# A change to a kernel

A Trainium2 kernel in Tile for eight cores. Each change is traced through the code before it is run; then its result is given, and at the end why.

## The inputs

From the reference program:

~~~python
D_MODEL = 1024
BATCH = 1
SEQ = 256
DEPTH = 1
DEC_BATCH = 1
DEC_SEQ = 2048
PAST_LEN = 256
GRID_W = 64
N_HEADS_A = 8
HEAD_DIM = 64
W_A = N_HEADS_A * HEAD_DIM
W_B = 512
CONV_K = 31
CONV_PAD = CONV_K // 2
WIN_R_MAX = 8
WIN_C = 16
EPS = 1e-6
PROJ_SPLITS = (W_A, 2 * W_A, 3 * W_A, 4 * W_A, 4 * W_A + 2 * W_B, 4 * W_A + 3 * W_B)
D_IN = 4 * W_A + 3 * W_B + 2 * D_MODEL
kernel_name = "gated_natten_conformer_prefix_diffusion"
_drawn_inputs = setup_float32
def setup_float32(seed: int = 0) -> dict:
    key = jax.random.key(0)
    ks = jax.random.split(key, 20)
    n = jax.random.normal
    f32 = jnp.float32
    return {
        "x_prompt": n(ks[0], (BATCH, SEQ, D_MODEL), f32),
        "x_sample": n(ks[1], (DEC_BATCH, DEC_SEQ, D_MODEL), f32),
        "cache_k": n(ks[2], (DEC_BATCH, DEPTH, PAST_LEN, N_HEADS_A, HEAD_DIM), f32),
        "cache_v": n(ks[3], (DEC_BATCH, DEPTH, PAST_LEN, N_HEADS_A, HEAD_DIM), f32),
        "c": n(ks[4], (DEC_BATCH, D_MODEL), f32),
        "c_ctx": n(ks[5], (D_MODEL,), f32),
        "rms_g": 1.0 + 0.1 * n(ks[6], (DEPTH, D_MODEL), f32),
        "w_ada": 0.5 * D_MODEL ** -0.5 * n(ks[7], (DEPTH, D_MODEL, 3 * D_MODEL), f32),
        "b_ada": 0.01 * n(ks[8], (DEPTH, 3 * D_MODEL), f32),
        "w_in": D_MODEL ** -0.5 * n(ks[9], (DEPTH, D_MODEL, D_IN), f32),
        "b_in": 0.01 * n(ks[10], (DEPTH, D_IN), f32),
        "rel_bias": 0.1 * n(ks[11], (DEPTH, N_HEADS_A, 2 * WIN_R_MAX - 1, 2 * WIN_C - 1), f32),
        "dw_w": CONV_K ** -0.5 * n(ks[12], (DEPTH, CONV_K, W_B), f32),
        "dw_b": 0.01 * n(ks[13], (DEPTH, W_B), f32),
        "ln_g": 1.0 + 0.1 * n(ks[14], (DEPTH, W_B), f32),
        "ln_b": 0.01 * n(ks[15], (DEPTH, W_B), f32),
        "w_proj_a": W_A ** -0.5 * n(ks[16], (DEPTH, W_A, D_MODEL), f32),
        "w_proj_b": W_B ** -0.5 * n(ks[17], (DEPTH, W_B, D_MODEL), f32),
        "w_out": D_MODEL ** -0.5 * n(ks[18], (DEPTH, D_MODEL, D_MODEL), f32),
        "final_g": 1.0 + 0.1 * n(ks[19], (D_MODEL,), f32),
    }
def setup_float32(seed=0):
    import zlib
    import numpy as np
    out = dict(_drawn_inputs(seed))
    spreads = {}
    factors = {'cache_k': 8.0,
     'cache_v': 7.398,
     'b_ada': 4.474,
     'b_in': 6.309,
     'rel_bias': 64.0,
     'dw_b': 8.0,
     'ln_g': 7.644,
     'ln_b': 64.0}
    for name, (base, spread) in spreads.items():
        noise = np.random.default_rng([zlib.crc32(name.encode()), seed]).standard_normal(out[name].shape)
        drawn = base * np.exp(spread * noise) if base else spread * noise
        out[name] = __import__('jax').numpy.asarray(drawn.astype(out[name].dtype))
    for name, factor in factors.items():
        out[name] = (out[name] * factor).astype(out[name].dtype)
    return out
def setup_inputs():
    return {k: jnp.asarray(v).astype(jnp.bfloat16) for k, v in setup_float32(0).items()}
~~~

## The kernel

This version passes the check below. Parts that the changes do not touch are left out, as marked.

~~~python
import concourse.bass as bass
import concourse.tile as tile
from concourse import mybir
from concourse.expressions_rust import smax, smin
from concourse.replica_groups import get_cc_xor_peer_info
BF = mybir.dt.bfloat16
F32 = mybir.dt.float32
I32 = mybir.dt.int32
AF = mybir.ActivationFunctionType
OP = mybir.AluOpType
AX = mybir.AxisListType
ALL = ("core_a", "core_b", "hbm")
GROUPS = [list(range(8))]
NEG = -1.0e30
EPS = 1e-6
KW = (0, 8, 24, 32)
def input_shard_spec():
    return {
        "w_ada": (None, None, ALL),
        "b_ada": (None, ALL),
        "rel_bias": (None, ALL, None, None),
        "cache_k": (None, None, None, ALL, None),
        "cache_v": (None, None, None, ALL, None),
    }
def kernel(tc, ins, outs):
    from contextlib import ExitStack
    with ExitStack() as ctx:
        _body(ctx, tc, ins, outs)
def _body(ctx, tc, ins, outs):
    nc = tc.nc
    V, S, P, T = nc.vector, nc.scalar, nc.gpsimd, nc.tensor
    ET = mybir.EngineType
    one = ctx.enter_context(tc.sbuf_pool(name="one", bufs=1))
    wp = ctx.enter_context(tc.sbuf_pool(name="wp", bufs=7))
    wk = ctx.enter_context(tc.sbuf_pool(name="wk", bufs=2))
    ps = ctx.enter_context(tc.psum_pool(name="ps", bufs=2))
    SYNC = mybir.DependencyInfo(mybir.DependencyClass.Sync, mybir.DependencyReason.DATA)
    def after(inst, dep):
        tc.add_manual_dep(inst.ins, dep.ins.name, SYNC, reason="bus order")
    def st(shape, dt, name, tag=None):
        return one.tile(shape, dt, name=name, tag=tag or name)
    def mm_ps(name="mmps"):
        return ps.tile([128, 512], F32, name=name, tag="mm", bufs=2)
    def s_ps(shape, dt, name="sps"):
        return ps.tile(shape, dt, name=name, tag="s", bufs=2)
    def pt_ps(shape, dt, name="ptps"):
        return ps.tile(shape, dt, name=name, tag="pt", bufs=1)
    def o_ps(shape, dt, name="ops"):
        return ps.tile(shape, dt, name=name, tag="o", bufs=1)
# ... lines 50 to 54 left out
    def wchunk(c0, name, dep=None):
        t = wp.tile([128, 8, 512], BF, name=name, tag="w")
        d = nc.sync.dma_start(out=t[:], in_=w_in_v[:, :, c0:c0 + 512])
        if dep is not None:
            after(d, dep)
        return t
# ... lines 61 to 68 left out
    S.dma_start(out=rows[8:16, :], in_=ins["c_ctx"][:].rearrange("(k p) -> k p", p=128))
    P.dma_start(out=rows[16:19, :], in_=ins["b_ada"][0].rearrange("(k p) -> k p", p=128))
    P.dma_start(out=rows[19:27, :], in_=ins["rms_g"][0].rearrange("(k p) -> k p", p=128))
# ... lines 72 to 75 left out
    P.affine_select(out=ident[:], in_=ident[:], compare_op=OP.not_equal, fill=1.0, base=0,
                    pattern=[[-1, 128]], channel_multiplier=1)
# ... lines 78 to 84 left out
    wz = wk.tile([128, 1536], BF, name="wz", tag="sb", bufs=2)
    V.memset(wz[:, 0:640], 0.0)
    VC = st([128, 2, 65], BF, "VC")
# ... lines 88 to 91 left out
    xs = st([128, 2, 1024], BF, "xs")
    for i in range(2):
        nc.sync.dma_start(out=xs[:, i, :], in_=xs_in[bass.ds(pid * 256 + 128 * i, 128), :])
    w_v = wp.tile([128, 8, 512], BF, name="w_v", tag="w")
# ... lines 96 to 98 left out
    tpad = nc.dram_tensor("tpad", [872], BF)
    P.dma_start(out=tpad[264:729].unsqueeze(0), in_=ins["rel_bias"][0, 0].rearrange("a b -> (a b)").unsqueeze(0))
    P.dma_start(out=tpad[0:264].unsqueeze(0), in_=zrow[:, 0:264])
    P.dma_start(out=tpad[729:872].unsqueeze(0), in_=zrow[:, 0:143])
    L = st([128, 640], BF, "L")
    nh = st([128, 3], F32, "nh")
# ... lines 105 to 119 left out
    S.dma_start(out=rows[27:35, :].rearrange("k (a p) -> k a p", a=2),
                in_=b_in[0:1024].rearrange("(a k p) -> k a p", a=2, p=64))
    S.dma_start(out=rows[35:71, :], in_=b_in[1024:5632].rearrange("(k p) -> k p", p=128))
# ... lines 123 to 126 left out
    def heat(n):
        ph = mm_ps("ph")
        for _ in range(n):
            T.matmul(ph[:], lhsT=wz[:, 0:128], rhs=wz[:, 128:640], start=True, stop=True)
# ... lines 131 to 142 left out
    inc = cc.remote_dma_broadcast_einops(modall[:], modm[:].rearrange("p a b -> p (a b)"),
                                         remote_sem=cc.sems[0], repeat="R p f -> S p R f")
    cc.wait_inc(cc.sems[0], inc, acquire=[modall[:]])
    modcc.__exit__(None, None, None)
    heat(9)
    after(nc.sync.dma_start(out=w_v[:, 4:8, :], in_=w_in_v[:, 4:8, 1024:1536]), i_mod)
# ... lines 149 to 161 left out
    def junk_t():
        return wk.tile([128, 1024], BF, name="junk", tag="pr", bufs=2)
# ... lines 164 to 179 left out
    pxs = [ps.tile([128, 2, 512], BF, name="px", tag="mm", bufs=2), ps.tile([128, 1, 512], BF, name="px", tag="mm", bufs=2),
# ... lines 181 to 192 left out
    P.affine_select(out=flip[:], in_=flip[:], compare_op=OP.not_equal, fill=1.0, base=-127,
                    pattern=[[1, 128]], channel_multiplier=1)
    P.affine_select(out=repm[:], in_=repm[:], compare_op=OP.not_equal, fill=1.0, base=0,
                    pattern=[[0, 8], [-1, 16]], channel_multiplier=1)
    P.affine_select(out=cm[:, 0], in_=cm[:, 0], compare_op=OP.is_ge, fill=NEG, base=8,
                    pattern=[[1, 32]], channel_multiplier=-1)
    P.affine_select(out=cm[:, 0, 16:32], in_=cm[:, 0, 16:32], compare_op=OP.is_ge, fill=NEG, base=7 - 16,
                    pattern=[[-1, 16]], channel_multiplier=1)
    P.affine_select(out=cm[:, 1], in_=cm[:, 1], compare_op=OP.is_ge, fill=NEG, base=0,
                    pattern=[[1, 32]], channel_multiplier=-1)
    P.affine_select(out=cm[:, 1], in_=cm[:, 1], compare_op=OP.is_ge, fill=NEG, base=15,
                    pattern=[[-1, 32]], channel_multiplier=1)
    P.affine_select(out=cm[:, 2, 0:16], in_=cm[:, 2, 0:16], compare_op=OP.is_ge, fill=NEG, base=-8,
                    pattern=[[1, 16]], channel_multiplier=-1)
    P.affine_select(out=cm[:, 2], in_=cm[:, 2], compare_op=OP.is_ge, fill=NEG, base=23,
                    pattern=[[-1, 32]], channel_multiplier=1)
    for rt, lo, n, base, step, cmul in ((0, 0, 16, 15, 16, -1), (0, 0, 16, 112, -16, 1),
                                        (1, 0, 16, 15, 16, -1), (1, 12, 4, 112, -16, 1),
                                        (2, 4, 4, 15 - 64, 16, -1), (2, 0, 16, 176, -16, 1)):
        P.affine_select(out=rm[:, rt, lo:lo + n], in_=rm[:, rt, lo:lo + n], compare_op=OP.is_ge, fill=NEG,
                        base=base + step * lo, pattern=[[step, n]], channel_multiplier=cmul)
    bias = st([128, 3, 3, 768], BF, "bias", "bias")
# ... lines 215 to 228 left out
    def bias_flip(ct, off, D, rts):
        pb = s_ps([128, 512], F32, "pb")
        u0 = off + 1 + 31 * (D + 1)
        view = bass.AP(Lr.tensor, Lr.offset + u0, [list(Lr.ap[0]), [31, 16], [1, 32]])
        T.matmul(pb[:], lhsT=flip[:], rhs=view, start=True, stop=True)
        for rt in rts:
            j0 = 0 if rt == 0 else 4
            dst = bias[:, rt, ct, 32 * j0:512]
            V.tensor_tensor(dst, pb[:, 32 * j0:512], dst, OP.add)
    def mask(ct):
        for rt in range(3):
            j0 = 0 if rt == 0 else 4
            P.tensor_tensor(bias[:, rt, ct, 32 * j0:512].rearrange("p (a b) -> p a b", b=32),
                            rm[:, rt, j0:16].unsqueeze(2).to_broadcast([128, 16 - j0, 32]),
                            cmr[:, ct, :].unsqueeze(1).to_broadcast([128, 16 - j0, 32]), OP.add)
# ... lines 244 to 284 left out
    RQK = st([128, 8, 288], BF, "RQK")
    RV = st([64, 8, 288], BF, "RV")
    VV = st([64, 8, 288], BF, "VV", "tb")
    QK = st([128, 8, 288], BF, "QK", "ta")
    KC = st([128, 256], BF, "KC")
# ... lines 290 to 294 left out
    def natural(dst, src):
        return ((dst[:, 0:256].rearrange("p (r i c) -> p i r c", r=4, i=2),
                 src[:, 32:288].rearrange("p (i r c) -> p i r c", i=2, r=4)),
                (dst[:, 256:288], src[:, 0:32]))
# ... lines 299 to 314 left out
    VW = st([128, 34, 65], BF, "VW", "tv")
    P.memset(VW[:, :, 64:65], 1.0)
    B4 = st([128, 4, 32], F32, "B4")
    P.tensor_copy(B4[:], I4[:].unsqueeze(1).to_broadcast([128, 4, 32]))
    identP = st([128, 2, 64], BF, "identP")
# ... lines 320 to 333 left out
    for h in range(8):
# ... lines 335 to 359 left out
        if 2 <= h:
            bias_flip(*flips[h - 2])
    cc.wait_inc(cc.sems[1], iv, acquire=[RV[:]])
    VA = st([64, 34, 128], BF, "VA", "tg")
    VAw = VA[:, 0:32, :].rearrange("p (s w) (r c) -> p w s r c", w=4, c=32)
# ... lines 365 to 368 left out
    iq = cc.remote_dma_broadcast_einops(RQK[:], QK[:], remote_sem=cc.sems[0], rearrange="R p S f -> S p R f")
    cc.wait_inc(cc.sems[0], iq, acquire=[RQK[:]])
    a2a.__exit__(None, None, None)
    Klo = st([64, 8, 288], BF, "Klo", "tc")
# ... lines 373 to 381 left out
    def proj(wt, m):
        p = mm_ps()
        for k in range(8):
            T.matmul(p[:, 0:288], lhsT=wt[:, k, 128 * m:128 * m + 128], rhs=hT[:, k, :],
                     start=(k == 0), stop=(k == 7))
        return p
    def glu_b(ct):
        p = proj(w_gb, ct)
        S.activation(tg[:, ct, :], p[:, 0:288], AF.Tanh, bias=hbgb[:, ct:ct + 1], scale=0.5)
    def glu_a(ct):
# ... lines 392 to 403 left out
        for dst, lo in ((smin(pid + 1, 7), (256, 318)), (smax(pid - 1, 0), (15, 301))):
            slot = hs[:, bass.ds(dst, 1), :].rearrange("p o (a f) -> p (o a) f", a=4)
            for e in range(2):
                P.tensor_copy(slot[:, :, 15 * e:15 * e + 15], ue[:, :, lo[e]:lo[e] + 15])
        n = c.remote_dma_broadcast_einops(hr[:], hs[:], remote_sem=c.sems[0], rearrange="R p S f -> S p R f")
        c.wait_inc(c.sems[0], n, acquire=[hr[:]])
        hx.__exit__(None, None, None)
    def halo():
        for src, lo, m in ((smax(pid - 1, 0), (0, 286), 0), (smin(pid + 1, 7), (271, 333), 1)):
            slot = hr[:, bass.ds(src, 1), :].rearrange("p o (a f) -> p (o a) f", a=4)
            for e in range(2):
                P.tensor_scalar(ue[:, :, lo[e]:lo[e] + 15], slot[:, :, 15 * e:15 * e + 15], mk[:, m:m + 1], None, OP.mult)
        for s in range(4):
            for gq in range(4):
                nc.sync.dma_start(out=U4[32 * s:32 * s + 32, :, gq, :], in_=ue[32 * gq:32 * gq + 32, :, s:s + 348])
        late_loads()
    late = {}
    def late_loads():
        wg[1] = wchunk(3584 + 512, "w_g1")
        late["wpb"] = wpb = wp.tile([128, 4, 1024], BF, name="wpb", tag="w")
        nc.sync.dma_start(out=wpb[:], in_=ins["w_proj_b"][0].rearrange("(k p) n -> p k n", p=128))
        late["fg"] = fg = st([128, 512], BF, "fg")
        for j in range(2):
            nc.sync.dma_start(out=fg[64 * j:64 * j + 64, :],
                              in_=ins["final_g"][512 * j:512 * j + 512].partition_broadcast(64))
        late["fgp"] = fgp = st([128, 256], BF, "fgp")
        late["xp2"] = xp2 = st([128, 256], BF, "xp2")
        for j in range(4):
            nc.sync.dma_start(out=fgp[32 * j:32 * j + 32, :],
                              in_=ins["final_g"][256 * j:256 * j + 256].partition_broadcast(32))
            nc.sync.dma_start(out=xp2[32 * j:32 * j + 32, :], in_=xp_in[bass.ds(pid * 32, 32), 256 * j:256 * j + 256])
        wo_v = ins["w_out"][0].rearrange("(k p) n -> p k n", p=128)
        late["wo"] = wo = []
        for i in range(2):
            t = wp.tile([128, 4, 1024], BF, name="wo%d" % i, tag="w")
            nc.sync.dma_start(out=t[:], in_=wo_v[:, 4 * i:4 * i + 4, :])
            wo.append(t)
        late["wpa"] = wpa = wp.tile([128, 4, 1024], BF, name="wpa", tag="w")
        nc.sync.dma_start(out=wpa[:], in_=ins["w_proj_a"][0].rearrange("(k p) n -> p k n", p=128))
    szb = st([128, 4, 288], BF, "szb")
    sza = st([64, 8, 288], BF, "sza")
    def silu_col(wt, m, bcols, hb, out):
        p = proj(wt, m)
        h = wk.tile([128, 288], BF, name="zh", tag="zh", bufs=2)
        V.tensor_scalar(h[:], p[:, 0:288], bcols[:, m:m + 1], 0.5, OP.add, OP.mult)
        t = wk.tile([128, 288], BF, name="zt", tag="zt", bufs=2)
        S.activation(t[:], h[:], AF.Tanh)
        if out is szb:
            V.scalar_tensor_tensor(out[:, m, :], t[:], 1.0, h[:], OP.add, OP.mult)
        else:
            for e in range(2):
                V.scalar_tensor_tensor(out[:, 2 * m + e, :], t[64 * e:64 * e + 64], 1.0, h[64 * e:64 * e + 64],
                                       OP.add, OP.mult)
    cv = {}
    def conv(ct):
        if ct == 0:
            cv["uc"] = st([128, 4, 288], BF, "uc", "t1a")
        uc = cv["uc"]
        p = mm_ps()
        for step in range(8):
            for gq in range(4):
                T.matmul(p[32 * gq:32 * gq + 32, 0:318], lhsT=W4[:, 8 * (4 * ct + gq) + step, :],
                         rhs=U4[:, ct, gq, 4 * step:4 * step + 318], start=(step == 0), stop=(step == 7),
                         skip_group_check=True)
        V.tensor_scalar(uc[:, ct, 32:288].rearrange("p (i r c) -> p i r c", i=2, r=4),
                        p[:, 0:256].rearrange("p (r i c) -> p i r c", r=4, i=2), dwb[:, ct:ct + 1], None, OP.add)
        V.tensor_scalar(uc[:, ct, 0:32], p[:, 286:318], dwb[:, ct:ct + 1], None, OP.add)
    def ln_mean():
        uc = cv["uc"]
        pm = mm_ps()
        for ct in range(4):
            T.matmul(pm[:, 0:288], lhsT=ones[:], rhs=uc[:, ct, :], start=(ct == 0), stop=(ct == 3))
        cv["dc"] = dc = st([128, 4, 288], BF, "dc", "t1b")
        V.tensor_tensor(dc[:], uc[:], pm[:, 0:288].unsqueeze(1).to_broadcast([128, 4, 288]), OP.subtract)
        cv["dq"] = dq = st([128, 4, 288], BF, "dq", "t1c")
        S.activation(dq[:], dc[:], AF.Square)
    yb = st([128, 4, 288], BF, "yb")
    vs = st([128, 3], F32, "vs")
    V.memset(vs[:], 1.0)
    vhi = st([128, 2, 3], BF, "vhi")
    toks = ((0, 128), (128, 256), (160, 288))
    def ln_var():
        dq = cv["dq"]
        pvv = mm_ps()
        for i, (lo, hi) in enumerate(toks):
            for ct in range(4):
                T.matmul(pvv[0:hi - lo, i:i + 1], lhsT=dq[:, ct, lo:hi], rhs=ones[:, 0:1], start=(ct == 0),
                         stop=(ct == 3), skip_group_check=True)
        V.tensor_scalar(vs[:], pvv[:, 0:3], EPS, None, OP.add)
        P.tensor_tensor(vs[:], vs[:], nh[:], OP.pow)
        P.tensor_copy(vhi[:, 0, :], vs[:])
        P.tensor_tensor(vhi[:, 1, :], vs[:], vhi[:, 0, :], OP.subtract)
    def ln_out():
        dc = cv["dc"]
        pr = mm_ps()
        for i, (lo, hi) in enumerate(((0, 128), (128, 160), (160, 288))):
            n = hi - lo
            for e in range(2):
                T.matmul(pr[:, lo:hi], lhsT=vhi[0:n, e, i:i + 1].to_broadcast([n, 128]), rhs=ident[0:n, 0:n],
                         start=(e == 0), stop=(e == 1))
        tn = st([128, 4, 288], BF, "tn", "t1c")
        V.tensor_tensor(tn[:], dc[:], pr[:, 0:288].unsqueeze(1).to_broadcast([128, 4, 288]), OP.mult)
        cv["vh"] = vh = st([128, 4, 288], BF, "vh", "t1a")
        for ct in range(4):
            V.tensor_scalar(vh[:, ct, :], tn[:, ct, :], hlng[:, ct:ct + 1], hlnb[:, ct:ct + 1], OP.mult, OP.add)
    def ln_act():
        vh = cv["vh"]
        cv["tv"] = tv = st([128, 4, 288], BF, "tv", "t1b")
        S.activation(tv[:], vh[:], AF.Tanh)
        V.tensor_tensor(vh[:], vh[:], szb[:], OP.mult)
    def ln_fin():
        V.scalar_tensor_tensor(yb[:], cv["tv"][:], 1.0, cv["vh"][:], OP.add, OP.mult)
    def gate(j):
        if j == 8:
            cv["tgt"] = st([128, 16, 288], BF, "tgt", "tg")
        p = proj(wg[j // 4], j % 4)
        S.activation(cv["tgt"][:, j, :], p[:, 0:288], AF.Tanh, bias=hbg[:, j:j + 1], scale=0.5)
    segs = ((0, 160), (160, 288))
    def proj_b(sg, o0, no):
        if sg == 0 and o0 == 0:
            cv["m2"] = st([128, 8, 288], BF, "m2")
        lo, hi = segs[sg]
        n = hi - lo
        p = mm_ps()
        for i in range(no):
            for k in range(4):
                T.matmul(p[:, n * i:n * i + n], lhsT=late["wpb"][:, k, 128 * (o0 + i):128 * (o0 + i) + 128],
                         rhs=yb[:, k, lo:hi], start=(k == 0), stop=(k == 3))
        V.scalar_tensor_tensor(cv["m2"][:, o0:o0 + no, lo:hi], cv["tgt"][:, 8 + o0:8 + o0 + no, lo:hi], 1.0,
                               p[:, 0:n * no].rearrange("p (a b) -> p a b", b=n), OP.add, OP.mult)
    gs = st([128, 1024], BF, "gs")
    gp = st([128, 256], F32, "gp")
    def gate_rows(hf):
        pg = mm_ps()
        if hf < 2:
            for kk in range(4):
                T.matmul(pg[:, 128 * kk:128 * kk + 128], lhsT=ghb[:, 4 * hf + kk, 0:1].to_broadcast([128, 128]),
                         rhs=ident[:], start=True, stop=True)
            S.copy(gs[:, 512 * hf:512 * hf + 512], pg[:])
        else:
            for j in range(4):
                for e in range(2):
                    T.matmul(pg[32 * j:32 * j + 32, 128 * e:128 * e + 128],
                             lhsT=ghb[:, 2 * j + e, 1:2].to_broadcast([128, 32]), rhs=ident[:], start=True, stop=True,
                             skip_group_check=True)
            S.copy(gp[:], pg[:, 0:256])
    wos = {}
    def scale_wout():
        wos["t"] = t = st([128, 8, 1024], BF, "wos", "tu")
        for k in range(8):
            P.tensor_tensor(t[:, k, :], late["wo"][k // 4][:, k % 4, :], gs[:], OP.mult)
    kvp = st([32, 1024], BF, "kvp")
    def kv_rows():
        psk = pt_ps([32, 512], BF, "psk")
        for h in range(8):
            T.transpose(psk[:, 64 * h:64 * h + 64], QK[64:128, h, 256:288], ident[64:128, 64:128])
        S.copy(kvp[:, 0:512], psk[:])
        psv = o_ps([32, 512], BF, "psv")
        for h in range(8):
            T.transpose(psv[:, 64 * h:64 * h + 64], VV[:, h, 256:288], ident[0:64, 0:64])
        V.tensor_copy(kvp[:, 512:1024], psv[:])
    zb = [lambda m=m: silu_col(w_zb, m, bzb, hvec[:, 24:28], szb) for m in range(4)]
    za = [lambda m=m: silu_col(w_za, m, bza, hvec[:, 12:16], sza) for m in range(4)]
    gates = [lambda j=j: gate(j) for j in range(16)]
    grow = [lambda hf=hf: gate_rows(hf) for hf in range(3)]
    cvs = [lambda ct=ct: conv(ct) for ct in range(4)]
    for ct in range(4):
        fillers += [(15, lambda ct=ct: glu_b(ct)), (15, lambda ct=ct: glu_a(ct))]
    fillers += [(12, gates[8]), (0, halo), (5, grow[0]), (12, gates[9]), (12, zb[0]), (5, grow[1]), (12, zb[1]), (2, grow[2]),
                (12, zb[2]), (12, zb[3]), (12, za[0]), (12, za[1]), (12, gates[10])]
# ... lines 574 to 580 left out
    def fill(n=1):
        for _ in range(n):
            if fillers:
                fillers.pop()[1]()
    QP = st([64, 8, 32], BF, "QP")
    V.tensor_copy(QP[:], RQK[0:64, :, 256:288])
    KP = st([64, 8, 32], BF, "KP")
    V.tensor_copy(KP[:], RQK[64:128, :, 256:288])
    V.tensor_copy(Klo[:, :, 0:256], RQK[64:128, :, 0:256])
    QT = st([128, 4, 256], BF, "QT")
    for w in range(4):
        for half in range(2):
            src = RQK[0:64, 4 * half:4 * half + 4, 0:256].rearrange("p s (r c) -> p s r c", c=64)[:, :, :, 16 * w:16 * w + 16]
            dst = QT[64 * half:64 * half + 64, w, 0:256].rearrange("p (s r c) -> p s r c", s=4, r=4)
            if half == 0:
                P.tensor_copy(dst, src)
            else:
                V.tensor_copy(dst, src)
    P.tensor_tensor(W4[:], I4[:].unsqueeze(1).to_broadcast([128, 128, 32]),
# ... lines 600 to 603 left out
    for q in range(3):
        n = 16 if q < 2 else 2
        pvw = pt_ps([128, 16, 64], BF, "pvw")
        for i in range(n):
            T.transpose(pvw[:, i, :], VA[:, 16 * q + i, :], ident[0:64, 0:64])
        if q == 1:
            S.copy(VW[:, 16 * q:16 * q + n, 0:64], pvw[:, 0:n, :])
        else:
            V.tensor_copy(VW[:, 16 * q:16 * q + n, 0:64], pvw[:, 0:n, :])
        fill(1)
    OT = st([64, 2304], BF, "OT", "ta")
    OTs = [OT[:, 0:1280].rearrange("p (a f) -> p a f", a=8), OT[:, 1280:2304].rearrange("p (a f) -> p a f", a=8)]
    ROs = [st([64, 8, 160], BF, "RO0"), st([64, 8, 128], BF, "RO1")]
    tiles = [("p", 0), ("p", 1)]
    for w in range(4):
# ... lines 619 to 622 left out
    def stage_s(pair):
        seqs, post = [], []
        for i in (2 * pair, 2 * pair + 1):
            b, w = tiles[i]
            sp = s_ps([128, 1024], F32, "sp")
            seq = []
            seqs.append(seq)
            if b == "p":
                seq.append((sp[:, 0:256], QP[:].rearrange("p a b -> p (a b)")[:, 128 * w:128 * w + 128],
                            KP[:].rearrange("p a b -> p (a b)")))
                post.append((i, sp, None))
                continue
            half = b // 2
            psl = slice(64 * half, 64 * half + 64)
            lhs = QT[psl, w, 128 * (b % 2):128 * (b % 2) + 128]
            kt = Klo[:] if half == 0 else RQK[64:128]
            if b == 0:
                s0, nb, c0 = 0, 3, 128
            elif b == 3:
                s0, nb, c0 = 5, 3, 128
            else:
                s0, nb, c0 = 2 * b - 1, 4, 0
            for j in range(nb):
                seq.append((sp[:, c0 + 128 * j:c0 + 128 * j + 128], lhs,
                            kt[:, s0 + j, 0:256].rearrange("p (r c) -> p r c", c=64)[:, :, KW[w]:KW[w] + 32]))
            seq.append((sp[:, 512:768], lhs, KC[psl, :]))
            post.append((i, sp, (s0, nb, c0)))
        for j in range(5):
            for seq in seqs:
                if j < len(seq):
                    T.matmul(seq[j][0], lhsT=seq[j][1], rhs=seq[j][2], start=True, stop=True)
        for i, sp, geo in post:
            b, w = tiles[i]
            pr = wk.tile([128, 768], BF, name="pr", tag="pr", bufs=2)
            nm = wk.tile([128, 1], F32, name="nm", tag="nm", bufs=3)
            if geo is None:
                V.tensor_reduce(nm[:], sp[:, 0:256], AX.X, OP.max, negate=True)
                S.activation(pr[:, 0:256], sp[:, 0:256], AF.Exp, bias=nm[:], scale=1.0)
                state[i] = (pr, [VW[:, 32, :], VW[:, 33, :]])
                continue
            s0, nb, c0 = geo
            rt = 1 if b == 0 else (2 if b == 3 else 0)
            cty = (0, 1, 1, 2)[w]
            sb = wk.tile([128, 768], F32, name="sb", tag="sb", bufs=2)
            V.tensor_tensor_reduce(sb[:, c0:768], sp[:, c0:768], bias[:, rt, cty, c0:768], -1.0, 3.0e38,
                                   OP.add, OP.min, nm[:])
            S.activation(pr[:, 0:768 - c0], sb[:, c0:768], AF.Exp, bias=nm[:], scale=-1.0)
            state[i] = (pr, [VW[:, 4 * (s0 + j) + w, :] for j in range(nb)] + [VC[:, 0, :], VC[:, 1, :]])
    def stage_t(i):
        pr, vb = state[i]
        nb = len(vb)
        ptp = pt_ps([128, 768], BF, "ptp") if i % 2 == 0 else ps.tile([128, 768], BF, name="ptp", tag="mm", bufs=2)
        for j in range(nb):
            T.transpose(ptp[:, 128 * j:128 * j + 128], pr[:, 128 * j:128 * j + 128], ident[:])
        pT = wk.tile([128, 768], BF, name="pT", tag="pT", bufs=2)
        if i % 2:
            V.tensor_copy(pT[:, 0:128 * nb], ptp[:, 0:128 * nb])
        else:
            S.copy(pT[:, 0:128 * nb], ptp[:, 0:128 * nb])
        state[i] = (pT, vb)
    pos = {}
    def stage_v(i):
        pT, vb = state[i]
        nb = len(vb)
        if i % 2 == 0:
            pos[i // 2] = ps.tile([128, 2, 128], F32, name="po", tag="o", bufs=1)
# ... lines 689 to 691 left out
        if i % 2:
            rc = wk.tile([128, 2], F32, name="rc", tag="rc", bufs=3)
            V.reciprocal(rc[:], po[:, :, 64])
            on = ons[i // 2] = wk.tile([128, 2, 64], BF, name="on", tag="on", bufs=2)
            V.tensor_tensor(on[:], po[:, :, 0:64], rc[:].unsqueeze(2).to_broadcast([128, 2, 64]), OP.mult)
    def stage_o(i):
        on = ons[i // 2]
        pot = ps.tile([128, 128], BF, name="pot", tag="o", bufs=1)
        T.transpose(pot[:], on[:].rearrange("p a b -> p (a b)"), ident[:])
        for e in range(2):
            b, w = tiles[i - 1 + e]
            src = pot[64 * e:64 * e + 64, :]
            if b == "p":
                src = src.rearrange("p (a b) -> p a b", a=4)
                dst = OTs[0][:, 4 * w:4 * w + 4, 0:32]
            else:
                src = src.rearrange("p (s r c) -> p s r c", s=2, r=4)
                o0 = 0 if w // 2 else 32
                dst = OTs[w // 2][:, 2 * b:2 * b + 2, o0:o0 + 128]
                dst = dst.rearrange("p s (r c) -> p s r c", c=32)[:, :, :, 16 * (w % 2):16 * (w % 2) + 16]
            S.copy(dst, src)
    n_p = len(tiles) // 2
    n_h = 4
    ya = st([128, 4, 288], BF, "ya", "szb")
    sze = sza[:].rearrange("p (m e) f -> p m e f", e=2)
    def gated(sg):
        lo, hi = segs[sg]
        ROe = ROs[sg][:].rearrange("p (m e) f -> p m e f", e=2)
        for e in range(2):
            V.tensor_tensor(ya[64 * e:64 * e + 64, :, lo:hi], ROe[:, :, e, :], sze[:, :, e, lo:hi], OP.mult)
    def proj_c(c, mid):
        lo = 32 + 64 * c
        p = mm_ps()
        for o in range(8):
            for k in range(4):
                T.matmul(p[:, 64 * o:64 * o + 64], lhsT=late["wpa"][:, k, 128 * o:128 * o + 128],
                         rhs=ya[:, k, lo:lo + 64], start=(k == 0), stop=(k == 3))
            if o == 3 and mid:
                mid()
        m1 = wk.tile([128, 512], BF, name="m1", tag="m1", bufs=2)
        m1v = m1[:].rearrange("p (a b) -> p a b", b=64)
        V.scalar_tensor_tensor(m1v, cv["tgt"][:, 0:8, lo:lo + 64], 1.0,
                               p[:].rearrange("p (a b) -> p a b", b=64), OP.add, OP.mult)
        V.tensor_tensor(cv["mT"][:, :, lo:lo + 64], m1v, cv["m2"][:, :, lo:lo + 64], OP.add)
    def proj_a(sg, o0, no, mid=None):
        if sg == 0 and o0 == 0:
            cv["mT"] = st([128, 8, 288], BF, "mT", "tw")
        lo, hi = segs[sg]
        n = hi - lo
        p = mm_ps()
        for i in range(no):
            for k in range(4):
                T.matmul(p[:, n * i:n * i + n], lhsT=late["wpa"][:, k, 128 * (o0 + i):128 * (o0 + i) + 128],
                         rhs=ya[:, k, lo:hi], start=(k == 0), stop=(k == 3))
            if mid and i == no // 2 - 1:
                mid()
        m1 = wk.tile([128, 512], BF, name="m1", tag="m1", bufs=2)
        m1v = m1[:, 0:n * no].rearrange("p (a b) -> p a b", b=n)
        V.scalar_tensor_tensor(m1v, cv["tgt"][:, o0:o0 + no, lo:hi], 1.0,
                               p[:, 0:n * no].rearrange("p (a b) -> p a b", b=n), OP.add, OP.mult)
        V.tensor_tensor(cv["mT"][:, o0:o0 + no, lo:hi], m1v, cv["m2"][:, o0:o0 + no, lo:hi], OP.add)
    acc = {}
    def res_in(c, pz):
        acc[c] = pz
        sel = identP[:, c // 2, :]
        for j in range(2):
            T.matmul(pz[64 * j:64 * j + 64, :], lhsT=sel, rhs=xs[:, c % 2, 512 * j:512 * j + 512],
                     start=True, stop=False, skip_group_check=True)
    def chunk_mm(c, ks):
        pz = acc[c]
        for k in ks:
            for j in range(2):
                T.matmul(pz[64 * j:64 * j + 64, :], lhsT=cv["mT"][:, k, 32 + 64 * c:96 + 64 * c],
                         rhs=wos["t"][:, k, 512 * j:512 * j + 512], start=False, stop=(k == 7), skip_group_check=True)
    def chunk_sq(c):
        s2 = acc["s", c] = wk.tile([128, 1], F32, name="s2", tag="s2", bufs=2)
        S.activation(junk_t()[:, 0:512], acc[c][:], AF.Square, accum_out=s2[:])
    def chunk_norm(c):
        psr = mm_ps("psr") if c != 1 else s_ps([128, 512], F32, "psr")
        T.matmul(psr[:, 0:1], lhsT=B2[:].rearrange("p a b -> p (a b)"), rhs=acc["s", c][:], start=True, stop=True)
        acc["r", c] = r2 = wk.tile([128, 1], F32, name="r2", tag="r2", bufs=2)
        V.tensor_scalar(r2[:], psr[:, 0:1], 1.0 / 1024, EPS, OP.mult, OP.add)
        P.tensor_tensor(r2[:], r2[:], nh[:, 0:1], OP.pow)
        acc["f", c] = zf = wk.tile([128, 512], F32, name="zf", tag="sb", bufs=2)
        V.tensor_tensor(zf[:], acc[c][:], late["fg"][:], OP.mult)
    def chunk_out(c):
        acc["y", c] = eys[c][:, 0, :]
        V.tensor_scalar(acc["y", c], acc["f", c][:], acc["r", c][:], None, OP.mult)
    def prompt_mm():
        pp = mm_ps()
        for k in range(8):
            for j in range(4):
                T.matmul(pp[32 * j:32 * j + 32, 0:256], lhsT=cv["mT"][:, k, 0:32],
                         rhs=late["wo"][k // 4][:, k % 4, 256 * j:256 * j + 256],
                         start=(k == 0), stop=(k == 7), skip_group_check=True)
        acc["p"] = pp
    def prompt_norm():
        pp = acc["p"]
        zp = acc["zp"] = st([128, 256], F32, "zp")
        V.tensor_tensor(zp[:], pp[:, 0:256], gp[:], OP.mult)
        V.tensor_tensor(zp[:], zp[:], late["xp2"][:], OP.add)
        ssp = st([128, 1], F32, "ssp")
        S.activation(junk_t()[:, 0:256], zp[:], AF.Square, accum_out=ssp[:])
        acc["ssp"] = ssp
    def prompt_rms():
        ssp = acc["ssp"]
        psp = mm_ps("psp")
        T.matmul(psp[:, 0:1], lhsT=B4[:].rearrange("p a b -> p (a b)"), rhs=ssp[:], start=True, stop=True)
        msp = st([128, 1], F32, "msp")
        V.tensor_scalar(msp[:], psp[:, 0:1], 1.0 / 1024, EPS, OP.mult, OP.add)
        rsp = st([128, 1], F32, "rsp")
        P.tensor_tensor(rsp[:], msp[:], nh[:, 0:1], OP.pow)
        acc["rsp"] = rsp
    def prompt_out():
        zp, rsp = acc["zp"], acc["rsp"]
        V.scalar_tensor_tensor(eyp[:, 0, :], zp[:], rsp[:], late["fgp"][:], OP.mult, OP.mult)
    sent = {}
    def gather(cc, sends, local=None, last=None):
        for arm in tc.SwitchCoreId([ET.Pool]):
            r = arm.logical % 8
            if r:
                peer = get_cc_xor_peer_info(arm.logical, r, node_id_4=arm.node_id_4)
                for sem, dst, src, buf in sends:
                    cc.remote_dma(dst(r), src, remote_sem=cc.sems[sem], pid=peer.peer_pid,
                                  local_sem=None if local is None else cc.sems[local],
                                  routing_id=peer.peer_routing_id, dma_engine_mask=peer.peer_dma_mask)
                if local is not None:
                    n = bin(peer.peer_dma_mask).count("1") * len(sends)
                    key = (arm.node_id_4, arm.logical)
                    sent[key] = sent.get(key, 0) + n
                if last:
                    cc.wait_inc(cc.sems[local], sent[key], acquire_for_writing=last, block_collective=True)
            else:
                inc = sum(bin(get_cc_xor_peer_info(arm.logical + q, q, node_id_4=arm.node_id_4).peer_dma_mask).count("1")
                          for q in range(1, 8))
                for sem, dst, src, buf in sends:
                    cc.wait_inc(cc.sems[sem], inc, acquire=[buf])
    def send_chunk(c):
        y, ey = acc["y", c], eys[c]
        gather(cB, [(3 + 2 * c + j, lambda r, j=j: ey[64 * j:64 * j + 64, r, :], y[64 * j:64 * j + 64, :],
                     ey[64 * j:64 * j + 64, 1:8, :]) for j in range(2)], local=2,
               last=[e[:, 0, :] for e in eys] + [eyp[:, 0, :]] if c == 3 else None)
    spid = nc.sync.partition_id()
    def put_kv():
        with tc.If(spid == 0):
            for t, o in ((0, outs[2]), (1, outs[3])):
                ov = o[0, 0].rearrange("(b q) h d -> q b (h d)", q=128)
                fsl = slice(512 * t, 512 * t + 512)
                nc.sync.dma_start(out=ov[0:32, 0, :], in_=kvp[:, fsl])
                nc.sync.dma_start(out=ov[32:128, 0, :], in_=lnds["kv"][32:128, 0, fsl])
                nc.sync.dma_start(out=ov[:, 1, :], in_=lnds["kv"][:, 1, fsl])
    def put_prompt():
        with tc.If(spid == 0):
            for j in range(4):
                fsl = slice(256 * j, 256 * j + 256)
                nc.sync.dma_start(out=outs[0][0, :, fsl].rearrange("(r p) f -> p r f", p=32),
                                  in_=eyp[32 * j:32 * j + 32, :, :])
    outv = outs[1][0].rearrange("(r h a i t) f -> i h a t r f", h=2, a=2, i=2, t=32)
    def put_chunk(c):
        ey = eys[c]
        with tc.If(spid == 0):
            for j in range(2):
                psl, fsl = slice(64 * j, 64 * j + 64), slice(512 * j, 512 * j + 512)
                for a in range(2):
                    nc.sync.dma_start(out=outv[c // 2, c % 2, a, :, :, fsl],
                                      in_=ey[64 * j + 32 * a:64 * j + 32 * a + 32, :, :])
    stage_s(0)
    fill(2)
    def pair(q, f):
        a, b = 2 * q, 2 * q + 1
        stage_t(a)
        f[0]()
        if q:
            stage_o(a - 1)
            if q - 1 == n_h:
                send_ro(0)
        stage_t(b)
        f[4]()
        if q + 1 < n_p:
            stage_s(q + 1)
        f[1]()
        stage_v(a)
        stage_v(b)
        f[2]()
        f[3]()
    def nop():
        pass
    lnds = {}
    def send_ro(i):
        lnds["t"] = lnd = wp.tile([128, 2, 2048], BF, name="lnd", tag="w")
        lnds["kv"] = kvl = lnd[:, 0, :].rearrange("p (a f) -> p a f", a=2)
        blk = tc.collective(replica_groups=GROUPS, shared_outs=[ROs[0][:], lnd[:]], sems=2)
        c = blk.__enter__()
        n = c.remote_dma_broadcast_einops(ROs[0][:], OTs[0], remote_sem=c.sems[0], rearrange="R p S f -> S p R f")
        c.wait_inc(c.sems[0], n, acquire=[ROs[0][:]])
        gather(c, [(1, lambda r: kvl[32 * (r % 4):32 * (r % 4) + 32, r // 4, :], kvp[:], kvl)])
        put_kv()
        blk.__exit__(None, None, None)
    for q in range(n_h + 1):
        left = 4 * (n_h + 1 - q)
        def f(left=left):
            goal = sum(w for w, _ in fillers) / state_left["n"]
            state_left["n"] -= 1
            got = 0
            while fillers and got + fillers[-1][0] / 2 <= goal:
                got += fillers[-1][0]
                fill()
        if q == 0:
            state_left = {"n": left}
        pair(q, [f] * 4 + [nop])
    fill(99)
    pb0 = [lambda o=o: proj_b(0, o[0], o[1]) for o in ((0, 3), (3, 3), (6, 2))]
    pa0 = [lambda o=o: proj_a(0, o[0], o[1]) for o in ((0, 3), (3, 3), (6, 2))]
    def more(n):
        def f():
            for _ in range(n):
                later.pop()()
        return f
    pair(5, [more(2), more(2), pb0[0], pb0[1], nop])
    pb0[2]()
    gated(0)
    pair(6, [more(2), more(2), nop, nop, nop])
    pa0[0]()
    pa0[1]()
    pair(7, [nop, lambda: proj_b(1, 0, 4), lambda: proj_b(1, 4, 4), nop, nop])
    stage_t(2 * n_p - 2)
    lnd = lnds["t"]
    eyp = lnd[:, 1, :].rearrange("p (a f) -> p a f", a=8)
    eys = [wp.tile([128, 8, 512], BF, name="ey%d" % c, tag="w") for c in range(3)]
    eys.append(st([128, 8, 512], BF, "ey3", "bias"))
    blkB = tc.collective(replica_groups=GROUPS, shared_outs=[ROs[1][:], eyp[:, 1:8, :]] + [e[:, 1:8, :] for e in eys], sems=11)
    cB = blkB.__enter__()
    pa0[2]()
    stage_o(2 * n_p - 3)
    stage_t(2 * n_p - 1)
    res_in(0, s_ps([128, 512], F32, "pz"))
    stage_v(2 * n_p - 2)
    stage_v(2 * n_p - 1)
    man.__exit__(None, None, None)
    man = tc.manual_schedule()
    man.__enter__()
    prompt_mm()
    stage_o(2 * n_p - 1)
    n1 = cB.remote_dma_broadcast_einops(ROs[1][:], OTs[1], remote_sem=cB.sems[0], rearrange="R p S f -> S p R f")
    cB.wait_inc(cB.sems[0], n1, acquire=[ROs[1][:]])
    prompt_norm()
    chunk_mm(0, range(6))
    prompt_rms()
    prompt_out()
    gather(cB, [(1, lambda r: eyp[:, r, :], eyp[:, 0, :], eyp[:, 1:8, :])], local=2)
    put_prompt()
    chunk_mm(0, range(6, 8))
    chunk_sq(0)
    res_in(1, s_ps([128, 512], F32, "pz"))
    chunk_mm(1, range(3))
    gated(1)
    chunk_norm(0)
    chunk_mm(1, range(3, 6))
    chunk_out(0)
    send_chunk(0)
    put_chunk(0)
    proj_c(2, None)
    chunk_mm(1, range(6, 8))
    chunk_sq(1)
    res_in(2, pt_ps([128, 512], F32, "pz"))
    res_in(3, o_ps([128, 512], F32, "pz"))
    proj_c(3, lambda: chunk_norm(1))
    chunk_out(1)
    send_chunk(1)
    put_chunk(1)
    chunk_mm(2, range(8))
    chunk_sq(2)
    chunk_mm(3, range(3))
    for c in (2, 3):
        chunk_norm(c)
        chunk_out(c)
        send_chunk(c)
        if c == 2:
            chunk_mm(3, range(3, 8))
            chunk_sq(3)
        put_chunk(c)
    blkB.__exit__(None, None, None)
    man.__exit__(None, None, None)
~~~

## The check

Each version is built for the chip and then run in the instruction-level simulator with its race detector on. The run must end, and the outputs must be finite and agree with the reference within bounds. A version can fail by a data race, a semaphore race, a deadlock, NaN or inf, wrong values, a read of memory that it has not written, or a refusal by the build. The simulator fills memory that was never written with NaN and refuses most reads of bytes that still belong to an earlier tile. Tile gives a tile its slot at its first write; tiles of one tag take their slots in the order in which the code first writes them, while other ready work may be reordered; a deadlock over slots is found when the kernel is built.

## Change 1, to the kernel above

~~~diff
--- before.py
+++ after.py
@@ -719,7 +719,18 @@
         ROe = ROs[sg][:].rearrange("p (m e) f -> p m e f", e=2)
         for e in range(2):
             V.tensor_tensor(ya[64 * e:64 * e + 64, :, lo:hi], ROe[:, :, e, :], sze[:, :, e, lo:hi], OP.mult)
-    def proj_c(c, mid):
+    def proj_bc(c, mid):
+        lo = 32 + 64 * c
+        p = mm_ps()
+        for o in range(8):
+            for k in range(4):
+                T.matmul(p[:, 64 * o:64 * o + 64], lhsT=late["wpb"][:, k, 128 * o:128 * o + 128],
+                         rhs=yb[:, k, lo:lo + 64], start=(k == 0), stop=(k == 3))
+            if o == 3 and mid:
+                mid()
+        V.scalar_tensor_tensor(cv["m2"][:, :, lo:lo + 64], cv["tgt"][:, 8:16, lo:lo + 64], 1.0,
+                               p[:].rearrange("p (a b) -> p a b", b=64), OP.add, OP.mult)
+    def proj_c(c, mid, mid2=None):
         lo = 32 + 64 * c
         p = mm_ps()
         for o in range(8):
@@ -732,6 +743,8 @@
         m1v = m1[:].rearrange("p (a b) -> p a b", b=64)
         V.scalar_tensor_tensor(m1v, cv["tgt"][:, 0:8, lo:lo + 64], 1.0,
                                p[:].rearrange("p (a b) -> p a b", b=64), OP.add, OP.mult)
+        if mid2:
+            mid2()
         V.tensor_tensor(cv["mT"][:, :, lo:lo + 64], m1v, cv["m2"][:, :, lo:lo + 64], OP.add)
     def proj_a(sg, o0, no, mid=None):
         if sg == 0 and o0 == 0:
@@ -777,6 +790,36 @@
     def chunk_out(c):
         acc["y", c] = eys[c][:, 0, :]
         V.tensor_scalar(acc["y", c], acc["f", c][:], acc["r", c][:], None, OP.mult)
+    def piece_in(q, pz):
+        acc["q", q] = pz
+        sel = identP[:, 1, 32 * q:32 * q + 32]
+        for j in range(4):
+            T.matmul(pz[32 * j:32 * j + 32, 0:256], lhsT=sel, rhs=xs[:, 1, 256 * j:256 * j + 256],
+                     start=True, stop=False, skip_group_check=True)
+    def piece_mm(q, ks):
+        pz = acc["q", q]
+        for k in ks:
+            for j in range(4):
+                T.matmul(pz[32 * j:32 * j + 32, 0:256], lhsT=cv["mT"][:, k, 224 + 32 * q:256 + 32 * q],
+                         rhs=wos["t"][:, k, 256 * j:256 * j + 256], start=False, stop=(k == 7), skip_group_check=True)
+    def piece_sq(q):
+        s2 = acc["qs", q] = wk.tile([128, 1], F32, name="s2", tag="s2", bufs=2)
+        S.activation(junk_t()[:, 0:256], acc["q", q][:, 0:256], AF.Square, accum_out=s2[:])
+    def piece_norm(q):
+        psr = mm_ps("psr")
+        T.matmul(psr[:, 0:1], lhsT=B4[:].rearrange("p a b -> p (a b)"), rhs=acc["qs", q][:], start=True, stop=True)
+        acc["qr", q] = r2 = wk.tile([128, 1], F32, name="r2", tag="r2", bufs=2)
+        V.tensor_scalar(r2[:], psr[:, 0:1], 1.0 / 1024, EPS, OP.mult, OP.add)
+        P.tensor_tensor(r2[:], r2[:], nh[:, 0:1], OP.pow)
+        acc["qf", q] = zf = wk.tile([128, 512], F32, name="zf", tag="sb", bufs=2)
+        V.tensor_tensor(zf[:, 0:256], acc["q", q][:, 0:256], late["fgp"][:], OP.mult)
+    def piece_out(q):
+        y = eqs[q]
+        V.tensor_scalar(y[:, 0, :], acc["qf", q][:, 0:256], acc["qr", q][:], None, OP.mult)
+    def piece_send(q):
+        y = eqs[q]
+        gather(cB, [(9 + q, lambda r: y[:, r, :], y[:, 0, :], y[:, 1:8, :])], local=2,
+               last=[e[:, 0, :] for e in eys + eqs] + [eyp[:, 0, :]] if q == 1 else None)
     def prompt_mm():
         pp = mm_ps()
         for k in range(8):
@@ -829,8 +872,7 @@
     def send_chunk(c):
         y, ey = acc["y", c], eys[c]
         gather(cB, [(3 + 2 * c + j, lambda r, j=j: ey[64 * j:64 * j + 64, r, :], y[64 * j:64 * j + 64, :],
-                     ey[64 * j:64 * j + 64, 1:8, :]) for j in range(2)], local=2,
-               last=[e[:, 0, :] for e in eys] + [eyp[:, 0, :]] if c == 3 else None)
+                     ey[64 * j:64 * j + 64, 1:8, :]) for j in range(2)], local=2)
     spid = nc.sync.partition_id()
     def put_kv():
         with tc.If(spid == 0):
@@ -840,21 +882,24 @@
                 nc.sync.dma_start(out=ov[0:32, 0, :], in_=kvp[:, fsl])
                 nc.sync.dma_start(out=ov[32:128, 0, :], in_=lnds["kv"][32:128, 0, fsl])
                 nc.sync.dma_start(out=ov[:, 1, :], in_=lnds["kv"][:, 1, fsl])
-    def put_prompt():
+    outv = outs[1][0].rearrange("(r h a i t) f -> i h a t r f", h=2, a=2, i=2, t=32)
+    def put_all():
         with tc.If(spid == 0):
+            for c in range(3):
+                ey = eys[c]
+                for j in range(2):
+                    fsl = slice(512 * j, 512 * j + 512)
+                    for a in range(2):
+                        nc.sync.dma_start(out=outv[c // 2, c % 2, a, :, :, fsl],
+                                          in_=ey[64 * j + 32 * a:64 * j + 32 * a + 32, :, :])
             for j in range(4):
                 fsl = slice(256 * j, 256 * j + 256)
                 nc.sync.dma_start(out=outs[0][0, :, fsl].rearrange("(r p) f -> p r f", p=32),
                                   in_=eyp[32 * j:32 * j + 32, :, :])
-    outv = outs[1][0].rearrange("(r h a i t) f -> i h a t r f", h=2, a=2, i=2, t=32)
-    def put_chunk(c):
-        ey = eys[c]
-        with tc.If(spid == 0):
-            for j in range(2):
-                psl, fsl = slice(64 * j, 64 * j + 64), slice(512 * j, 512 * j + 512)
-                for a in range(2):
-                    nc.sync.dma_start(out=outv[c // 2, c % 2, a, :, :, fsl],
-                                      in_=ey[64 * j + 32 * a:64 * j + 32 * a + 32, :, :])
+            for q in range(2):
+                for j in range(4):
+                    nc.sync.dma_start(out=outv[1, 1, q, :, :, 256 * j:256 * j + 256],
+                                      in_=eqs[q][32 * j:32 * j + 32, :, :])
     stage_s(0)
     fill(2)
     def pair(q, f):
@@ -913,13 +958,14 @@
     pair(6, [more(2), more(2), nop, nop, nop])
     pa0[0]()
     pa0[1]()
-    pair(7, [nop, lambda: proj_b(1, 0, 4), lambda: proj_b(1, 4, 4), nop, nop])
+    pair(7, [nop, lambda: proj_bc(2, None), nop, nop, nop])
     stage_t(2 * n_p - 2)
     lnd = lnds["t"]
     eyp = lnd[:, 1, :].rearrange("p (a f) -> p a f", a=8)
     eys = [wp.tile([128, 8, 512], BF, name="ey%d" % c, tag="w") for c in range(3)]
-    eys.append(st([128, 8, 512], BF, "ey3", "bias"))
-    blkB = tc.collective(replica_groups=GROUPS, shared_outs=[ROs[1][:], eyp[:, 1:8, :]] + [e[:, 1:8, :] for e in eys], sems=11)
+    eq = st([128, 2, 8, 256], BF, "eq", "bias")
+    eqs = [eq[:, q] for q in range(2)]
+    blkB = tc.collective(replica_groups=GROUPS, shared_outs=[ROs[1][:], eyp[:, 1:8, :]] + [e[:, 1:8, :] for e in eys + eqs], sems=11)
     cB = blkB.__enter__()
     pa0[2]()
     stage_o(2 * n_p - 3)
@@ -930,45 +976,53 @@
     man.__exit__(None, None, None)
     man = tc.manual_schedule()
     man.__enter__()
-    prompt_mm()
+    chunk_mm(0, range(4))
     stage_o(2 * n_p - 1)
     n1 = cB.remote_dma_broadcast_einops(ROs[1][:], OTs[1], remote_sem=cB.sems[0], rearrange="R p S f -> S p R f")
     cB.wait_inc(cB.sems[0], n1, acquire=[ROs[1][:]])
+    chunk_mm(0, range(4, 8))
+    chunk_sq(0)
+    res_in(1, s_ps([128, 512], F32, "pz"))
+    chunk_mm(1, range(4))
+    chunk_norm(0)
+    chunk_out(0)
+    send_chunk(0)
+    chunk_mm(1, range(4, 8))
+    chunk_sq(1)
+    gated(1)
+    def finish(c):
+        chunk_norm(c)
+        chunk_out(c)
+        send_chunk(c)
+    def between():
+        finish(1)
+        proj_c(2, None)
+    proj_bc(3, between)
+    res_in(2, pt_ps([128, 512], F32, "pz"))
+    piece_in(0, o_ps([128, 512], F32, "pz"))
+    chunk_mm(2, range(8))
+    chunk_sq(2)
+    def out2():
+        chunk_out(2)
+        send_chunk(2)
+    proj_c(3, lambda: chunk_norm(2), out2)
+    piece_in(1, s_ps([128, 512], F32, "pz"))
+    prompt_mm()
     prompt_norm()
-    chunk_mm(0, range(6))
+    piece_mm(0, range(8))
+    piece_sq(0)
     prompt_rms()
     prompt_out()
     gather(cB, [(1, lambda r: eyp[:, r, :], eyp[:, 0, :], eyp[:, 1:8, :])], local=2)
-    put_prompt()
-    chunk_mm(0, range(6, 8))
-    chunk_sq(0)
-    res_in(1, s_ps([128, 512], F32, "pz"))
-    chunk_mm(1, range(3))
-    gated(1)
-    chunk_norm(0)
-    chunk_mm(1, range(3, 6))
-    chunk_out(0)
-    send_chunk(0)
-    put_chunk(0)
-    proj_c(2, None)
-    chunk_mm(1, range(6, 8))
-    chunk_sq(1)
-    res_in(2, pt_ps([128, 512], F32, "pz"))
-    res_in(3, o_ps([128, 512], F32, "pz"))
-    proj_c(3, lambda: chunk_norm(1))
-    chunk_out(1)
-    send_chunk(1)
-    put_chunk(1)
-    chunk_mm(2, range(8))
-    chunk_sq(2)
-    chunk_mm(3, range(3))
-    for c in (2, 3):
-        chunk_norm(c)
-        chunk_out(c)
-        send_chunk(c)
-        if c == 2:
-            chunk_mm(3, range(3, 8))
-            chunk_sq(3)
-        put_chunk(c)
+    piece_mm(1, range(3))
+    piece_norm(0)
+    piece_out(0)
+    piece_send(0)
+    piece_mm(1, range(3, 8))
+    piece_sq(1)
+    piece_norm(1)
+    piece_out(1)
+    piece_send(1)
+    put_all()
     blkB.__exit__(None, None, None)
     man.__exit__(None, None, None)
~~~

### Trace

1. The hunks, in order.
 - `proj_bc(c, mid)` is new: 32 matmuls read `late["wpb"]` and `yb` into one `mm` bank, then `m2[:, :, lo:lo+64]` is written. `proj_c` gains `mid2`.
 - `piece_in/mm/sq/norm/out/send` are new. They split chunk 3 into two 32-token pieces. They touch a PSUM `pz` tile, tags `s2`, `r2`, `sb`, `pr` and `mm`, and semaphores 9 and 10.
 - `send_chunk` loses `last`, which moves to `piece_send(1)`.
 - `put_prompt` and `put_chunk` merge into `put_all` at the end.
 - `pair(7, ...)` now runs only `proj_bc(2, None)` in place of both `proj_b(1, ...)` calls.
 - `ey3` becomes `eq` [128,2,8,256] in tag `bias`, with two views in `shared_outs`.
 - The tail is reordered: chunks 0 and 1 first, `proj_bc(3, between)` inside the collective, and `prompt_mm` late.

2. Coverage of `m2`. Segment 1 is 160:288. `proj_bc(2)` has lo = 32+128 = 160 and writes 160:224. `proj_bc(3)` has lo = 224 and writes 224:288. `proj_c(2)` reads 160:224, already written in pair 7. `proj_c(3)` comes after `proj_bc(3)` ends. The PSUM tile is 8*64 = 512 fp32, exactly one bank. No byte of `m2` is read unwritten.

3. Piece arithmetic. `mT` columns 224+32q to 256+32q give 224:256 and 256:288, which is chunk 3. `identP[:, 1, 32q:32q+32]` with `xs[:, 1, ...]` takes the same rows as `c // 2 = 1`, `c % 2 = 1` did. Feature block j goes to partitions 32j to 32j+32, columns 256j onward. `fgp` is loaded in that layout, and `B4` sums the four blocks because it is `I4` repeated over 4x32. In the output, `outv[1, 1, q, :, :, 256 * j:256 * j + 256]` has shape [32, 8, 256], like `eqs[q][32j:32j+32]`. The old chunk put row 32a+t at index a, so q = a. The values agree.

4. Accumulation bits. `piece_in` issues one `start=True` per 32-partition quadrant, and `piece_mm` accumulates with `start=False`. The Trainium skill's PSUM page says a first matmul clears the bank only over the quadrants it writes. Four different quadrants, so does a later j clear an earlier one? No: 32j to 32j+32 is exactly one quadrant each.

5. PSUM tags. For `mm` with 2 slots, the first writes are `proj_bc(3)` p in X, `proj_c(2)` p in Y, `proj_c(3)` p in Y (after the DVE read of p in `proj_c(2)`), and psr of chunk 2 in X (after the DVE read that ends `proj_bc(3)`). Does `between` need a third? `chunk_norm(1)` uses `s_ps`, so no. For `s`: pz0 A, pz1 B, psr(1) A, `piece_in(1)` A. psr(1)'s last read is the `r2` of chunk 1, in `finish(1)`, which is earlier. `pt` holds pz2; `o` holds piece 0 after the copies of `stage_o(17)`. These tags do not close a cycle.

6. SBUF `wk` tags. `sb`, `s2` and `r2` have 2 slots each and serve chunk 0, 1, 2, piece 0, piece 1 in order. Each is read by its `chunk_out` or `piece_out` before the second next allocation. `eq` is 2*8*256*2 = 8192 bytes per partition, as `ey3` was, inside the 13824 of `bias`. The last read of `bias` is `stage_s(8)` in pair 7.

7. Semaphores. `sems=11` gives indices 0 to 10. Chunks 0 to 2 use 3 to 8, pieces use 9 and 10, the prompt 1, local 2, RO 0. No index repeats. The `last` wait sits in the final gather, and `sent[key]` then counts every send. `put_all` follows all waits in the code.

8. Tag `w` of pool `wp`: `bufs=7`, every tile 8 KiB. Which `w` tiles are still to be read when `blkB` is entered?
 - `wpb`: read by `proj_bc(3)`, after the entry.
 - `wo0`, `wo1`: read by `prompt_mm`, after the entry.
 - `wpa`: read by `pa0[2]`, `proj_c(2)` and `proj_c(3)`, after the entry.
 - `lnd`: `eyp = lnd[:, 1, :]` is written and read through the whole block.
 That is 5 slots held. `eys = [wp.tile(... tag="w") for c in range(3)]` asks for 3 more, 8 in all, against 7.

9. The same count before the change: `proj_b(1, 0, 4)` and `proj_b(1, 4, 4)` in pair 7 were the last reads of `wpb`. At entry `wo0`, `wo1`, `wpa` and `lnd` were held, 4, plus 3 gives 7. It fitted exactly, with nothing spare.

10. Could the third `ey` get its slot late enough? If only `chunk_out(2)` claimed it, that write follows the second half of `proj_bc(3)`, and `wpb` would be free. But `shared_outs=[... ] + [e[:, 1:8, :] for e in eys + eqs]` hands all three to the peers at the entry, since remote cores may write there from then on. `lnd` supports this reading: in `send_ro` it has no local write before the gather, and its only claim before the gather is `shared_outs=[ROs[0][:], lnd[:]]`. So `ey0`, `ey1` and `ey2` all need addresses at `blkB.__enter__()`.

11. Can PE run ahead of the entry and release `wpb`? The last `wpb` reads are `proj_bc(3)` o = 4..7. In PE order they stand behind `between()`, which holds the `proj_c(2)` matmuls. Those read `ya` columns 160:224, written by `gated(1)`, which reads `ROs[1]`. `ROs[1]` arrives by `cB.remote_dma_broadcast_einops`, waited on by `cB.wait_inc(cB.sems[0], n1, ...)`, inside the block. `between` also calls `finish(1)`, which writes and sends `ey1` through `cB`. So the release of `wpb` waits on the collective, and the collective's entry waits on a slot that only `wpb` can give in time.

12. Could another holder leave first? `wo0` and `wo1` leave after `prompt_mm`, now after `proj_c(3)`. `wpa` leaves after `proj_c(3)`, `lnd` at the end. All are later than `wpb`, and all behind the same entry. The tail is under `manual_schedule`, so its written order is not rearranged to escape. The cycle is closed: entry, `ROs[1]`, `gated(1)`, `proj_c(2)`, `proj_bc(3)`, `wpb` release, slot for the third `ey`, entry.

13. Weighing. The arithmetic, banks, semaphore indices and output layout hold up. The slot demand of tag `w` is 8 against 7 on every schedule, and it is met at build, before any run. The one uncertainty is whether `shared_outs` claims the slot at entry; `lnd` points to yes. The forecast is a deadlock over the slots of `w`, reported when the kernel is built.

Verdict before the run: it deadlocks (chance of passing: 8 in 100).

### Result

The version deadlocked.

~~~text
concourse.bass_interp.DeadlockException: Deadlock detected!
Tile ey1_2518 (needed by I-2521, InstRemoteDMABroadcastHostgenTriggerAnt from kernel.py::969) is waiting for a slot of tag 'w' of pool 'wp' (bufs=7); only 6 of that tag's slots are held (by ey0_2517, lnd_1653, wo0_972, wo1_974, wpa_976, wpb_957).
If the tiles on a line above must be live at the same time, raise bufs= for their tag or give some of them another tag.
Core 0, ins I-2522, InstRegisterAlu from kernel.py::969 deadlocked waiting for instruction I-2521, InstRemoteDMABroadcastHostgenTriggerAnt from kernel.py::969 to start in instruction I-2522
Core 0, ins I-2581, InstRemoteDMABroadcastHostgenTriggerAnt from kernel.py::981 deadlocked waiting for instruction I-2521, InstRemoteDMABroadcastHostgenTriggerAnt from kernel.py::969 to complete in instruction I-2581
Core 0, ins I-2581, InstRemoteDMABroadcastHostgenTriggerAnt from kernel.py::981 deadlocked waiting for instruction I-2522, InstRegisterAlu from kernel.py::969 to start in instruction I-2581
Core 0, ins I-2582, InstRemoteWaitInc from kernel.py::982 deadlocked waiting for instruction I-2581, InstRemoteDMABroadcastHostgenTriggerAnt from kernel.py::981 to complete in instruction I-2582
Core 0, ins I-2582, InstRemoteWaitInc from kernel.py::982 deadlocked waiting for instruction I-2521, InstRemoteDMABroadcastHostgenTriggerAnt from kernel.py::969 to start in instruction I-2582
Core 0, ins I-2609, InstTensorTensor from kernel.py::787 deadlocked waiting for instruction I-2582, InstRemoteWaitInc from kernel.py::982 to start in instruction I-2609
Core 0, ins I-2612, InstTensorScalarPtr from kernel.py::792 deadlocked waiting for instruction I-2609, InstTensorTensor from kernel.py::787 to complete in instruction I-2612
Core 0, ins I-2613, BassTileSwitchBlock from kernel.py::853 deadlocked waiting for instruction I-2612, InstTensorScalarPtr from kernel.py::792 to complete in instruction I-2613
[cut]
~~~

## Trying a fix

Steps 8 and 12 found it: tag `w`, holders `wpb`, `wo0`, `wo1`, `wpa`, `lnd`. The message stops already at `ey1`, with six of seven slots held. A repair that keeps `bufs` and the tags must free two before entry: an early `prompt_mm` releases `wo0` and `wo1` without the collective.

~~~diff
--- before.py
+++ after.py
@@ -977,8 +977,10 @@
     man = tc.manual_schedule()
     man.__enter__()
+    prompt_mm()
     chunk_mm(0, range(4))
     stage_o(2 * n_p - 1)
     n1 = cB.remote_dma_broadcast_einops(ROs[1][:], OTs[1], remote_sem=cB.sems[0], rearrange="R p S f -> S p R f")
     cB.wait_inc(cB.sems[0], n1, acquire=[ROs[1][:]])
+    prompt_norm()
     chunk_mm(0, range(4, 8))
     chunk_sq(0)
@@ -1008,6 +1010,4 @@
     proj_c(3, lambda: chunk_norm(2), out2)
     piece_in(1, s_ps([128, 512], F32, "pz"))
-    prompt_mm()
-    prompt_norm()
     piece_mm(0, range(8))
     piece_sq(0)
~~~

`prompt_mm` reads only `mT` columns 0:32 and `wo0`, `wo1`, so both slots leave without `cB`; `wpb`, `wpa`, `lnd` and three `ey` tiles make six, within either count. `prompt_norm` empties its `mm` bank before `proj_bc(3)` needs it. The pieces, `proj_bc` and the late prompt sending stay. The remaining risk is a fault in the new sends or tags that the deadlock hid. Chance of passing: 79 in 100.

The patched version passed the check.

The pass confirms that releasing `wo0` and `wo1` without the collective cures the fault; it was not run on a chip. It does not show that `prompt_norm` had to move with `prompt_mm`, nor why a slot stood empty. "Must free two" is not settled: by step 8's count of 8 for 7 one freed slot would be enough, by the six held slots of the message two are needed, and the patch frees two. The patch gives up the late place of both calls. `proj_bc(3)` before the entry would free only `wpb`; by step 8's count that is enough, but it was not run.

## Why change 1 failed

The rule comes from the code and the message: every tile in a collective's `shared_outs` needs its slot at the entry, so where the tag has too few slots for them beside those still held there, enough of the held ones must be released by work that does not depend on that collective. Before the change two things gave that: `wpb` was last read in pair 7, and `prompt_mm`, though written after the entry, stood ahead of all matmuls that depend on `ROs[1]`, so `wo0` and `wo1` could leave.

On a chip. The build stops while the instructions are being ordered, so no program exists and nothing reaches a chip.

The trace in hindsight. The forecast was right. Steps 8, 10 and 11 decided it.

Step 9's "It fitted exactly, with nothing spare" is false: the earlier `prompt_mm` released `wo0` and `wo1` without the collective, which left `wpa`, `lnd` and three `ey` tiles, 5 of 7.



Step 12's "slot for the third `ey`" is false: the message stops at `ey1`, the second.

Step 5's "the first writes are `proj_bc(3)` p in X" is false: `chunk_norm(0)` takes an `mm` psr before it. Two slots still suffice: the patched version keeps that psr and passes.

Step 6's "Each is read by its `chunk_out` or `piece_out`" is false for `s2`: its reader is the psr matmul in `chunk_norm` or `piece_norm`, which is earlier still.

Step 13's "on every schedule" says too much: it is the written order of the matmuls that holds `wpb`, `wo0` and `wo1` past the entry.

Step 3 rested on left-out lines for `identP` and `I4`; the patched version keeps that arithmetic and passes. The message settles step 13's doubt whether `shared_outs` claims slots at the entry.

To carry over. When a change moves a tile's last read or write past the entry of a collective, or behind work that waits on it, or adds a tile to `shared_outs`, count that tag's tiles first written before the entry whose last read or write depends on the collective and every tile of the tag in `shared_outs`, each tile once, against `bufs`. A read written after the entry can still release its slot in time if neither it nor anything ahead of it on its engine waits, directly or through another engine, on the entry or on what the collective delivers.
